# A change to a kernel

A Trainium2 kernel in raw Bass. Each change is traced through the code before it is run; then its result is given, and at the end why.

## The inputs

From the reference program:

~~~python
D_MODEL = 1024
BATCH = 1
SEQ = 256
DEPTH = 2
GRID_W = 64
CTX_LEN = 256
N_MIXERS = 3
D_FF = 2816
N_MOD = 9
EPS = 1e-6
SSD_D_INNER = 2 * D_MODEL
SSD_HEAD_DIM = 64
SSD_N_HEADS = SSD_D_INNER // SSD_HEAD_DIM
SSD_N_GROUPS = 4
SSD_D_STATE = 128
SSD_CONV_W = 5
SSD_CHUNK = 128
SSD_GN = SSD_N_GROUPS * SSD_D_STATE
SSD_CONV_DIM = SSD_D_INNER + 2 * SSD_GN
SSD_IN_DIM = SSD_D_INNER + SSD_CONV_DIM + 2 * SSD_N_HEADS
POOL_WINDOWS = (2, 4, 8, 16)
POOL_GROUPS = 4
POOL_GROUP_DIM = D_MODEL // POOL_GROUPS
HY_ORDER = 2
HY_SHORT_W = 3
HY_EMB_DIM = 33
HY_BANDS = (HY_EMB_DIM - 1) // 2
HY_FILTER_HIDDEN = 64
HY_MAX_DECAY = math.log(1e-2) / 0.3
HY_MIN_DECAY = math.log(1e-2) / 1.5
D_MIX = D_MODEL
HEAD_DIM = 64
N_Q_HEADS = 8
N_KV_HEADS = 2
GQA_GROUP = N_Q_HEADS // N_KV_HEADS
D_ATTN = N_Q_HEADS * HEAD_DIM
D_KV = N_KV_HEADS * HEAD_DIM
WINDOW = 128
ATT_BLOCK = 128
N_BUCKETS = 32
MAX_DISTANCE = 128
D_CONV = D_MIX // 4
CONV_WIDTH = 3
D_SGU = D_MIX // 4
SGU_GROUPS = 4
def setup_inputs(seed=0):
    out = dict(first_inputs(seed))
    for name, value in second_inputs(seed + 1).items():
        if name != "x":
            out[name + "_2"] = value
    return out
def setup_inputs(seed=0):
    import zlib
    import numpy as np
    out = dict(_drawn_inputs(seed))
    spreads = {}
    factors = {'ctx': 3.204,
     'ssd_conv_b': 5.695,
     'ssd_d': 4.73,
     'ssd_norm_g': 3.448,
     'pool_b': 6.861,
     'norm1_g_2': 5.423,
     'norm2_g_2': 8.0,
     'q_norm_g_2': 8.0,
     'k_norm_g_2': 8.0,
     'attn_sink_2': 7.869,
     'sgu_b_2': 8.0,
     'out_norm_g_2': 6.158}
    for name, (base, spread) in spreads.items():
        noise = np.random.default_rng([zlib.crc32(name.encode()), seed]).standard_normal(out[name].shape)
        drawn = base * np.exp(spread * noise) if base else spread * noise
        out[name] = __import__('jax').numpy.asarray(drawn.astype(out[name].dtype))
    for name, factor in factors.items():
        out[name] = (out[name] * factor).astype(out[name].dtype)
    return out
~~~

## The kernel

This version passes the check below. Parts that the changes do not touch are left out, as marked.

~~~python
from contextlib import ExitStack
import concourse.bass as bass
from concourse import mybir
F32 = mybir.dt.float32
U32 = mybir.dt.uint32
ACT = mybir.ActivationFunctionType
ALU = mybir.AluOpType
AX_X = mybir.AxisListType.X
P = 128
D = 1024
KB = D // P
T = 256
TT = T // P
# ... lines 14 to 16 left out
RING = 6
TILE = 2048
H, HD, G, N = 32, 64, 4, 128
D_INNER = H * HD
XB = D_INNER // P
CONV_W = 5
Q = 128
NCH = T // Q
# ... lines 25 to 27 left out
PH, TOPK, KEYS = 8, 16, 128
PICKS = PH * TOPK
# ... lines 30 to 37 left out
def consumed(stage, i):
    return BASE[stage] + i + 1
ADA = [("ada_w", 0, 3, 6, 0, 2), ("ada_w", 1, 0, 6, 0, 0), ("ada_w", 1, 6, 3, 0, 0), ("w_ada2", 0, 0, 6, 2, 0), ("w_ada2", 1, 0, 6, 2, 0)]
# ... lines 41 to 57 left out
def program(nc, A, stop=None):
    ctx = ExitStack()
    with ctx:
# ... lines 61 to 65 left out
        hT = sb("hT", [P, KB, T])
        u = sb("u", [P, KB, T])
        sq = sb("sq", [P, KB, T])
# ... lines 69 to 73 left out
        ones = sb("ones", [P, P])
# ... lines 75 to 82 left out
        mod0c = sb("mod0c", [P, 72])
# ... lines 84 to 93 left out
        arena = sb("arena", [P, AREA])
        psum = ctx.enter_context(nc.psum_tensor("psum", [P, 8, 512], F32))
        def at(off, *dims):
            n = 1
            for d in dims:
                n *= d
            assert off + n <= AREA, (off, dims)
            v = arena[:, off:off + n]
            if len(dims) == 1:
                return v
            names = "abcde"[:len(dims)]
            return v.rearrange(f"p ({' '.join(names)}) -> p {' '.join(names)}",
                               **{k: d for k, d in zip(names, dims)})
        def col(name, i, n=1):
            return cols[:, COLS[name][0] + i:COLS[name][0] + i + n]
# ... lines 109 to 111 left out
        asum = at(14336, 8, D)
        asum2 = at(22528, 3, D)
# ... lines 114 to 116 left out
        xtok = at(10240, NCH, D_INNER)
        btok = at(14336, NCH, G * N)
        xw = at(15360, 2, D_INNER)
        h_first = at(19456, 2, D_INNER)
# ... lines 121 to 129 stand in the diff
        diff = at(27544, NCH, 64)
        eal = at(27672, NCH, 64)
        wdt = at(27800, NCH, 64)
        dtw = at(25112, 3, T)[0:64]
        exp_a = sb("exp_a", [64, 1])
        cbm = at(25112, NCH, 2, 512)
        grstd = xw[:, 0, 0:1024].rearrange("p (a b) -> p a b", a=4)
# ... lines 137 to 148 left out
        AO = 3072
# ... lines 150 to 153 left out
        vtok = at(AO + 7936, TT, P)
        prob = at(AO + 8192, HEADS, T)
        probT = at(AO + 10240, HEADS, 2, P)
        small = at(AO + 12288, 8, HEADS)
        zpad = at(AO + 12352, 2, T + 2)
        cacc = at(AO + 12868, 2, T)
        vc = at(AO + 13380, 2, T)
        vrs = at(AO + 13892, 2, T)
        vntok = at(AO + 14404, TT, T)
        ors = at(AO + 14916, 3, T)
        gq8 = at(AO + 15684, 1)
# ... lines 165 to 174 stand in the diff
        PO = AO + 20480
        topv = at(PO, 16, TOPK)
        topf = at(PO + 256, 16, TOPK)
        dtop = at(PO + 512, 16, TOPK)
        bestv = at(PO + 768, PH, TOPK)
# ... lines 180 to 184 left out
        gate = at(PO + 1536, TT, PICKS)
        dots = at(PO + 1792, TT, PICKS)
        wexp = at(PO + 2048, TT, PICKS)
        dots16 = at(PO + 2304, TOPK)
        w16 = at(PO + 2320, TOPK)
        gsum = at(PO + 2336, 2, PH)
        gsub = at(PO + 2352, PH, TOPK)
        topi = sb("topi", [P, 16, TOPK], U32)
# ... lines 193 to 202 left out
        weights_consumed = sem("weights_consumed")
# ... lines 204 to 215 left out
        mods_ready = sem("mods_ready")
# ... lines 217 to 222 left out
        u_ready = sem("u_ready")
# ... lines 224 to 239 left out
        xw_ready = sem("xw_ready")
        state_done = sem("state_done")
        state_added = sem("state_added")
        cb_done = sem("cb_done")
        cbm_ready = sem("cbm_ready")
        xdt_ready = sem("xdt_ready")
        bc_done = sem("bc_done")
        seg_ready = sem("seg_ready")
        expseg_ready = sem("expseg_ready")
        expbc_ready = sem("expbc_ready")
        m_ready = sem("m_ready")
        eoff_ready = sem("eoff_ready")
        y_done = sem("y_done")
# ... lines 253 to 305 left out
        eidx_ready = sem("eidx_ready")
# ... lines 307 to 310 left out
        dots_saved = sem("dots_saved")
        dots_ready = sem("dots_ready")
# ... lines 313 to 318 left out
        NORMS = [
            (xT, col("norm_g", 0, 8), modcol(mod0, 0), modcol(mod0, 1), (x_in, 16), 1),
            (hT, col("norm_g", 0, 8), modcol(mod0c, 0), modcol(mod0c, 1), (h_in_sem, 16), 1),
# ... lines 322 to 335 left out
        FFN_GATE = [modcol(mod0, 2), modcol(mod0c, 2), modcol(mod0, 8), modcol(mod1, 2), modcol(mod1, 8)]
        FFN_DST = [xT, hT, xT, xT, xT]
        def u_done(n):
            return 8 * (n if n <= FINAL else n - 1)
        def place(h):
            return (h % 2) * (HEADS // 2) + h // 2
        def bank(b, off=0, n=512):
            return psum[:, b, off:off + n]
        def h_state(d, second):
            if not second:
                return h_first[:, d, :]
# ... lines 347 to 352 stand in the diff
            loaded = [0]
            def load(src, a, b):
                n = loaded[0]
                loaded[0] += 1
                if n >= RING:
                    sp.wait_ge(weights_consumed, n - RING + 1)
# ... lines 359 to 366 left out
            def load_ffn(n, l, f):
# ... lines 368 to 376 left out
                name, layer, group, count, _, _ = ADA[n]
                ada = rows_of(A[name][layer])
                if n == 2:
                    sp.wait_ge(weights_consumed, consumed("ssd_out", 7))
# ... lines 381 to 383 left out
                first = loaded[0]
                with sp.Fori(0, (FFN_ITERS - 3) // 2, 1) as it:
                    for j in range(6):
                        slot = (first + j) % RING
                        sp.wait_ge(weights_consumed, it * 6 + (first + j - RING + 1))
# ... lines 389 to 394 left out
                        sp.dma_start(dst, src).then_inc(weights_in[slot], 16)
                        if j < count:
                            sp.wait_ge(ada_step, it * ADA_STEPS[n] + (ADA_BASE[n] - ADA_STEPS[n] + ada_last(n, j)))
# ... lines 398 to 428 left out
        def _(pe):
            taken = [0]
# ... lines 431 to 435 left out
            def mm(out, lhsT, rhs, start, stop, shared=False):
                return nc.tensor.matmul(out, lhsT, rhs, start=start, stop=stop, skip_group_check=shared)
            def transpose(out, in_):
                return nc.tensor.transpose(out, in_, ident[0:in_.shape[0], 0:in_.shape[0]])
            def ada_rows(groups):
                for g in groups:
                    for i in range(4):
                        w = tile().rearrange("p (k n) -> p k n", k=2)
                        for k in range(2):
                            for half in range(2):
                                ins = mm(psum[0:2, 2 * g + half, :], silu_c[:, 2 * i + k, 0:2], w[:, k, half * 512:(half + 1) * 512],
                                         i == 0 and k == 0, i == 3 and k == 1)
                        ins.then_inc(weights_consumed, 1)
# ... lines 449 to 453 left out
            def ada_sums(n):
                count = ADA[n][3] + ADA[n][5]
# ... lines 456 to 467 stand in the diff
            def ffn(n):
                base = n * FFN_ITERS
                src = u
                def half(w, out):
                    w = w.rearrange("p (k n) -> p k n", k=KB)
                    for b in range(2):
                        for k in range(KB):
                            ins = mm(out[:, b * T:(b + 1) * T], w[:, k, b * P:(b + 1) * P], src[:, k, :], k == 0, k == KB - 1)
                    ins.then_inc(weights_consumed, 1)
                def down(w, s, first, last):
                    w = w.rearrange("p (f n) -> p f n", f=2)
                    for f in range(2):
                        for d in range(KB):
                            ins = mm(bank(d // 2, (d % 2) * T, T), w[:, f, d * P:(d + 1) * P],
                                     hid[:, s, f * T:(f + 1) * T], first and f == 0 and d % 2 == 0, last and f == 1, True)
                    ins.then_inc(weights_consumed, 1)
                def slot(i):
                    return wring[:, i % RING, :]
# ... lines 486 to 492 stand in the diff
                down(tile(), 0, True, False)
# ... lines 494 to 497 left out
                w0 = taken[0]
                with pe.Fori(0, (FFN_ITERS - 3) // 2, 1) as it:
                    for j in range(2):
                        for k in range(3):
                            i = w0 + 3 * j + k
                            if k == 2:
                                pe.wait_ge(hid_ready, it * 2 + (base + 3 + j))
                            pe.wait_ge(weights_in[i % RING], it * 16 + 16 * (i // RING + 1))
# ... lines 506 to 512 left out
            def project(stage, i, count, evicted, before, src, kb, width):
# ... lines 514 to 516 left out
                for b in range((width + P - 1) // P):
                    m = min(P, width - b * P)
                    for k in range(kb):
                        ins = mm(psum[0:m, i % 4, b * T:(b + 1) * T], w[:, k, b * P:b * P + m], src[:, k, :],
                                 k == 0, k == kb - 1)
                ins.then_inc(weights_consumed, 1)
# ... lines 523 to 525 left out
            ada_rows((0, 1))
            norm_sums(0)
# ... lines 528 to 537 stand in the diff
                n = 21 if lat else 11
                for i in range(n):
# ... lines 540 to 563 left out
            def ssd_states(k, c):
                pe.wait_ge(xw_ready, k + 1)
                if k == 0:
                    pe.wait_ge(proj_evicted, 11)
                elif k == 4:
# ... lines 569 to 572 left out
                    pe.wait_ge(tok_evicted, 10 if k == 0 else 20)
                for g in range(G):
# ... lines 575 to 581 stand in the diff
                ssd_states(k, first_chunk(d) if i == 0 else 1 - first_chunk(d))
            norm_sums(3)
# ... lines 584 to 588 left out
            for c in range(NCH):
                for g in range(G):
                    ins = mm(bank(4 + c, g * P, P), xbc[:, 16 + g, c * P:c * P + P], xbc[:, 20 + g, c * P:c * P + P],
                             True, True)
            ins.then_inc(cb_done, 1)
# ... lines 594 to 607 stand in the diff
                c, jb, d = BATCHES[b]
                pe.wait_ge(m_ready, b + 1)
                pe.wait_ge(eoff_ready, b + 1)
                pe.wait_ge(xdt_ready, 2 * c + d + 1)
                t = c * 8 + jb
                if d == 0 and t >= 2:
                    pe.wait_ge(y_evicted, t - 1)
                state = h_state(d, c != first_chunk(d))
# ... lines 616 to 628 stand in the diff
            for g in range(G):
                for k in range(4):
                    ins = mm(bank(g // 2, (g % 2) * T, T), ones[:], z[:, 4 * g + k, :], k == 0, k == 3)
# ... lines 632 to 636 left out
            norm_sums(4)
            ffn(2)
# ... lines 639 to 647 stand in the diff
            for g in range(4):
                for b in range(2):
                    for k in range(2):
                        ins = mm(bank(g, b * T, T), w[:, g, k, b * P:(b + 1) * P], pooled[:, 2 * g + k, :], k == 0, k == 1)
            ins.then_inc(weights_consumed, 1)
            norm_sums(7)
            ffn(4)
            norm_sums(FINAL)
            pe.wait_ge(std_ready, FINAL + 1)
            ada_sums(4)
# ... lines 658 to 661 left out
            for l in range(2):
                norm_sums(9 + 2 * l)
                pe.wait_ge(u_ready, u_done(10 + 2 * l))
# ... lines 665 to 736 left out
                pe.wait_ge(u_ready, u_done(11 + 2 * l))
# ... lines 738 to 751 left out
                ins.then_inc(weights_consumed, 1)
# ... lines 753 to 759 left out
        def _(act):
            def f(out, in_, fn, **kw):
                return nc.scalar.activation(out, in_, fn, **kw)
            act.dma_start(xT[:], A["xT"]).then_inc(x_in, 16)
            act.dma_start(hT[:], A["hT"]).then_inc(h_in_sem, 16)
            act.dma_start(rowp[:], A["sgu_b"]).then_inc(rows_in, 16)
            act.dma_start(sink[:], A["sink"].unsqueeze(0).to_broadcast([P, 2, HEADS])).then_inc(rows_in, 16)
            act.wait_ge(cols_in, 16)
            f(silu_c[:, :, 0], col("c", 0, 8), ACT.Silu).then_inc(silu_c_ready, 1)
            f(silu_c[:, :, 1], col("c_ctx", 0, 8), ACT.Silu).then_inc(silu_c_ready, 1)
            f(silu_c[:, :, 2], col("c2", 0, 8), ACT.Silu).then_inc(silu_c_ready, 1)
            f(exp_a[:], cols[0:64, COLS["a_log"][0]:COLS["a_log"][0] + 1], ACT.Exp).then_inc(act_step, 1)
            def norm(n):
                src, _, shift, _, (ready, value), _ = NORMS[n]
                act.wait_ge(ready, value)
                if n:
                    act.wait_ge(ms_ready, n)
                f(sq[:], src[:], ACT.Square).then_inc(sq_ready, 1)
                act.wait_ge(ms_ready, n + 1)
                f(std[:], bank(7, 0, T), ACT.Sqrt, scale=1.0 / D, bias=eps[:, 0:1]).then_inc(std_ready, 1)
                if n == FINAL:
                    return
                for k in range(KB):
                    act.wait_ge(un_ready, u_done(n) + k + 1)
                    f(u[:, k, :], u[:, k, :], ACT.Identity, bias=shift[:, k:k + 1]).then_inc(u_ready, 1)
            def ffn(n):
                base = n * FFN_ITERS
                name = f"ffn{n}"
                def silu(i, wait_tile, wait_hid):
                    act.wait_ge(weights_consumed, wait_tile)
# ... lines 790 to 803 left out
            def ssd_project(lat):
                name = "proj_lat" if lat else "proj_ctx"
                act.wait_ge(weights_consumed, consumed(name, 0))
# ... lines 807 to 815 left out
                for i in range(nconv):
                    t = 10 * lat + i
                    act.wait_ge(weights_consumed, consumed(name, 1 + i))
# ... lines 819 to 822 left out
                    if i == 0:
                        act.wait_ge(negabs_ready, lat + 1)
                        f(dtw[:, 0, :], dtw[:, 0, :], ACT.Exp).then_inc(expabs_ready, 1)
# ... lines 826 to 828 left out
                for i in range(8 if lat else 0):
                    act.wait_ge(weights_consumed, consumed(name, 13 + i))
# ... lines 831 to 833 left out
                f(diff[:], diff[:], ACT.Exp).then_inc(decay_ready, 1)
                f(eal[:], bank(6, 384, 128).rearrange("p (a b) -> p a b", a=NCH), ACT.Exp).then_inc(decay_ready, 1)
            norm(2)
            ssd_project(0)
            norm(3)
# ... lines 839 to 849 stand in the diff
            f(grstd, psum[:, 0:2, :].rearrange("p a (b c) -> p (a b) c", b=2), ACT.Sqrt, scale=1.0 / 512, bias=eps[:, 0:1]) \
                .then_inc(gstd_ready, 1)
            norm(4)
            ffn(2)
            norm(5)
            ffn(3)
            norm(6)
            norm(7)
            ffn(4)
            norm(FINAL)
            act.wait_ge(bias_in, 16)
            for l in range(2):
                norm(9 + 2 * l)
                for i in range(8):
                    act.wait_ge(weights_consumed, consumed(f"w_in{l}", i))
                    f(proj[:, 2 * i:2 * i + 2, :], bank(i % 4).rearrange("p (a b) -> p a b", a=2), ACT.Identity) \
                        .then_inc(win_evicted, 1)
                    if i == 2:
                        act.wait_ge(win_evicted, 8 * l + 3)
                        f(sq[:, 0:5, :], proj[:, 0:5, :], ACT.Square).then_inc(qksq_ready, 1)
# ... lines 870 to 877 left out
                for n in range(TT):
# ... lines 879 to 886 left out
                    f(small[:, 3, :], small[:, 3, :], ACT.Exp).then_inc(pexp_ready, 1)
                act.wait_ge(heads_ready, 2 * l + 2)
                act.wait_ge(pv_evicted, 2 * l + 2)
                f(sq[:], merged, ACT.Square).then_inc(osq_ready, 1)
# ... lines 891 to 894 left out
                norm(10 + 2 * l)
                for i in range(8):
                    act.wait_ge(weights_consumed, consumed(f"wq{l}", i))
                    f(qT[:, 2 * i:2 * i + 2, :], bank(i % 4).rearrange("p (a b) -> p a b", a=2), ACT.Identity) \
                        .then_inc(wq_evicted, 1)
                for t in range(TT):
                    if t == 0:
# ... lines 902 to 908 stand in the diff
                    f(gsub, gsub, ACT.Exp).then_inc(gexp_ready, 1)
                for t in range(TT):
                    act.wait_ge(dots_ready, 2 * l + t + 1)
                    f(wexp[:, t, :], dots[:, t, :], ACT.Gelu).then_inc(gelu_ready, 1)
        @block.vector
        def _(dve):
            steps = [0]
            v = nc.vector
            def tick(ins):
                ins.then_inc(dve_step, 1)
                steps[0] += 1
                return ins
            def settle():
                dve.wait_ge(dve_step, steps[0])
            def tt(out, a, b, op):
                return v.tensor_tensor(out, a, b, op)
            def stt(out, a, s, b, op0, op1):
                return v.scalar_tensor_tensor(out=out, in0=a, scalar=s, in1=b, op0=op0, op1=op1)
            def ts(out, a, s1, s2=None, op0=ALU.mult, op1=None):
                return v.tensor_scalar(out, a, s1, s2, op0, op1) if op1 is not None else v.tensor_scalar(out, a, s1, None, op0)
# ... lines 929 to 933 left out
            v.memset(gsum[0:1, 0, 0:1], 0.0).then_inc(rows_free, SLOTS)
            v.memset(gsum[0:1, 0, 1:2], 0.0).then_inc(ada_step, ADA_FREE)
            def mods_first(groups, n):
                for g in groups:
                    dve.wait_ge(weights_consumed, consumed("ada0", 4 * g + 3))
# ... lines 939 to 942 left out
                tick(tt(mod0[:, lo:hi], ps[:, lo:hi, 0], col("ada_b0", lo, hi - lo), ALU.add))
                tt(mod0c[:, lo:hi], ps[:, lo:hi, 1], col("ada_b0", lo, hi - lo), ALU.add).then_inc(mods_ready, 1)
            def mods(n):
                name, layer, group, count, _, also = ADA[n]
# ... lines 947 to 954 stand in the diff
                dve.wait_ge(ready, value)
                if n == FINAL:
                    dve.wait_ge(std_ready, n + 1)
                    dve.wait_ge(ms_ready, n + 1)
                    tick(v.reciprocal(rstd[:], std[:]))
                    settle()
                    for k in range(KB):
                        ins = stt(xT[:, k, :], xT[:, k, :], col("final_g", k), rstd[:], ALU.mult, ALU.mult)
                    ins.then_inc(x_ready, 1)
                    return
                dve.wait_ge(mods_ready, mods_count)
                tick(stt(gscale[:, n, :], scale, 1.0, g, ALU.add, ALU.mult))
                dve.wait_ge(std_ready, n + 1)
                tick(v.reciprocal(rstd[:], std[:]))
                settle()
                if n == 3:
                    dve.wait_ge(weights_consumed, consumed("proj_ctx", 10))
                for k in range(KB):
                    stt(u[:, k, :], src[:, k, :], gscale[:, n, k:k + 1], rstd[:], ALU.mult, ALU.mult).then_inc(un_ready, 1)
            def ffn(n):
                base = n * FFN_ITERS
                name = f"ffn{n}"
                def product(i, wait_tile, wait_silu, wait_down):
                    dve.wait_ge(weights_consumed, wait_tile)
                    dve.wait_ge(silu_ready, wait_silu)
                    tt(hid[:, i % 2, :], sg[:, i % 2, :], bank(6 + i % 2), ALU.mult).then_inc(hid_ready, 1)
                if n == 0:
                    dve.wait_ge(mods_ready, 2)
                tick(ts(hgate[:, n, :], FFN_GATE[n], 0.5))
                _, _, _, count, vec, also = ADA[n]
# ... lines 985 to 993 left out
                with dve.Fori(0, ADA_TURNS, 1) as it:
                    dve.wait_ge(ada_step, it * ADA_STEPS[n] + ADA_BASE[n])
                    v.tensor_copy(cpair[:], silu_c[:, bass.ds(it * 2, 2), :]).then_inc(cpair_set, 1)
                    dve.wait_ge(cpair_set, it + (ADA_TURNS * n + 1))
                    for j in range(2):
                        product(3 + j, it * 6 + consumed(name, 9 + 3 * j), it * 2 + (base + 4 + j), None)
                        for t in range(3 * j, min(3 * j + 3, count)):
                            dve.wait_ge(ada_in[t], it * 16 + 16 * (slot_uses[t] + 1))
                            for k in range(2):
                                for which in range(1 + (t < also)):
                                    if k and not which:
                                        dve.wait_ge(ada_step, it * ADA_STEPS[n] + (ADA_BASE[n] + ada_last(n, t) - 1 - (t < also)))
# ... lines 1006 to 1008 left out
                dve.wait_ge(weights_consumed, consumed(name, 32))
# ... lines 1010 to 1015 left out
            mods_first((0, 1), 1)
# ... lines 1017 to 1027 stand in the diff
            def softplus(lat):
                val, dt, a = dt64[:, 0, :], dt64[:, 1, :], dt64[:, 2, :]
# ... lines 1030 to 1036 left out
                tick(ts(r, e, 2.0, op0=ALU.add))
# ... lines 1038 to 1055 left out
                ts(a, dt, exp_a[:, 0:1], -1.0, ALU.mult, ALU.mult).then_inc(dt_ready, 1)
# ... lines 1057 to 1082 left out
            def sums(lat):
# ... lines 1084 to 1086 left out
                v.tensor_copy(da_tok.rearrange("p a b -> p (a b)"), bank(6, 0, 256)).then_inc(da_evicted, 1)
# ... lines 1088 to 1092 left out
                tt(diff, tot, acum, ALU.subtract).then_inc(diff_ready, 1)
            def tokens(lat):
                sums(lat)
                for i in range(10):
                    g, c = i // 2, i % 2
                    dve.wait_ge(tok_done, 10 * lat + i + 1)
                    dst = xtok[:, c, 512 * g:512 * g + 512] if g < 4 else btok[:, c, :]
                    v.tensor_copy(dst, bank(4 + i % 2)).then_inc(tok_evicted, 1)
                dve.wait_ge(decay_ready, 2 * lat + 2)
                dve.wait_ge(tok_evicted, 10 * lat + 10)
# ... lines 1103 to 1110 stand in the diff
            psum_state = psum[:, 0:4, :].rearrange("p a b -> p (a b)")
# ... lines 1112 to 1118 stand in the diff
                dve.wait_ge(state_done, k + 1)
                if first:
# ... lines 1121 to 1130 left out
            norm(3)
# ... lines 1132 to 1135 left out
                    dve.wait_ge(ms_ready, 4)
                states(4 + d, d, first_chunk(d), h_state(d, True), h_first[:, d, :], False)
# ... lines 1138 to 1162 stand in the diff
                dve.wait_ge(y_done, b + 1)
                for j in range(2):
                    blk = 2 * jb + j
# ... lines 1166 to 1186 stand in the diff
            tt(xbc[:, 8:16, :], xbc[:, 8:16, :], z[:, 8:16, :], ALU.mult).then_inc(gated_ready, 1)
            dve.wait_ge(gstd_ready, 1)
            tick(v.reciprocal(grstd, grstd))
            settle()
            for k in range(XB):
                ins = stt(xbc[:, k, :], xbc[:, k, :], col("ssd_ng", k), grstd[:, k // 4, :], ALU.mult, ALU.mult)
            ins.then_inc(gnorm_ready, 1)
            for i in range(8):
                dve.wait_ge(weights_consumed, consumed("ssd_out", i))
# ... lines 1196 to 1199 left out
            norm(4)
            ffn(2)
            norm(5)
# ... lines 1203 to 1210 stand in the diff
            for g in range(4):
                ug = u[:, 2 * g:2 * g + 2, :].rearrange("p a (r c) -> p (a r) c", r=4)
# ... lines 1213 to 1241 left out
                of = o.rearrange("p a r c -> p a (r c)")
                tick(tt(of, of, rcnt[:, g:g + 1, :].to_broadcast([P, 2, T]), ALU.mult))
# ... lines 1244 to 1249 stand in the diff
            settle()
            for k in range(KB):
                ins = stt(xT[:, k, :], pooled[:, k, :], mod1[:, 40 + k:41 + k], xT[:, k, :], ALU.mult, ALU.add)
            ins.then_inc(x_ready, 1)
            norm(7)
            ffn(4)
            norm(FINAL)
            mods(4)
# ... lines 1258 to 1260 left out
            tt(sgw.rearrange("p a g t -> p (a g) t"), sgw.rearrange("p a g t -> p (a g) t"),
               tri[:, :].unsqueeze(1).to_broadcast([P, 8, P]), ALU.mult).then_inc(sgw_ready, 1)
            def top16(vals, idx, src, spare, n):
                for i in range(n):
                    ins = v.max(out=vals[:, i, 0:8], in_=src[:, i, :])
                tick(ins)
                settle()
                for i in range(n):
                    v.max_index(out=idx[:, i, 0:8], in_max=vals[:, i, 0:8], in_values=src[:, i, :])
                    ins = v.match_replace(out=spare[:, i, :], in_to_replace=vals[:, i, 0:8], in_values=src[:, i, :], imm_value=-3.0e38)
                tick(ins)
                settle()
                for i in range(n):
                    ins = v.max(out=vals[:, i, 8:16], in_=spare[:, i, :])
                tick(ins)
                settle()
                for i in range(n):
                    ins = v.max_index(out=idx[:, i, 8:16], in_max=vals[:, i, 8:16], in_values=spare[:, i, :])
                tick(ins)
                settle()
            def attend(l):
# ... lines 1282 to 1351 left out
                v.memset(gsum[:, 0, :], 0.0).then_inc(heads_ready, 1)
# ... lines 1353 to 1356 left out
                for k in range(8):
                    g = 0 if k < 4 else 1 + (k - 4) // 2
                    ins = stt(merged[:, k, :], merged[:, k, :], col("out_g", 8 * l + k), ors[:, g, :], ALU.mult, ALU.mult)
                ins.then_inc(merged_ready, 1)
                for i in range(4):
                    dve.wait_ge(weights_consumed, consumed(f"w_out{l}", i))
                    for b in range(2):
# ... lines 1364 to 1372 stand in the diff
                        tv[:, :, 1, :].unsqueeze(2).to_broadcast([P, PH, TOPK, TOPK]), ALU.add))
# ... lines 1374 to 1379 stand in the diff
                settle()
                geb = ge.rearrange("p (a m) -> p a m", m=TOPK)
                ge4 = ge.rearrange("p (h k m) -> p h k m", h=PH, k=TOPK)
                tmpb = tmp.rearrange("p (a m) -> p a m", m=TOPK)
                tmp4 = tmp.rearrange("p (h k m) -> p h k m", h=PH, k=TOPK)
                dt4 = dtop.rearrange("p (h two) m -> p h two m", two=2)
                for half, (where, found) in enumerate(((posf, e1), (jrem, e2))):
                    tick(tt(geb, where.unsqueeze(2).to_broadcast([P, PICKS, TOPK]),
                            thr[:, half:half + 1, :].to_broadcast([P, PICKS, TOPK]), ALU.is_ge))
                    settle()
                    if half == 0:
                        tick(v.tensor_reduce(isum, geb, AX_X, ALU.add))
                    tick(tt(tmp4, ge4, dt4[:, :, half, :].unsqueeze(2).to_broadcast([P, PH, TOPK, TOPK]), ALU.mult))
                    settle()
                    tick(v.tensor_reduce(found, tmpb, AX_X, ALU.add))
                    if half == 0:
                        tick(stt(jrem, isum, -float(TOPK), posf, ALU.mult, ALU.add))
                    settle()
                tick(stt(e1, e1, float(KEYS), e2, ALU.mult, ALU.add))
                settle()
                v.tensor_copy(eidx[:, t, :], e1).then_inc(eidx_ready, 1)
                dve.wait_ge(gexp_ready, 2 * l + t + 1)
                tick(v.tensor_reduce(gsum[:, 0, :], gsub, AX_X, ALU.add))
                settle()
                tick(v.reciprocal(gsum[:, 1, :], gsum[:, 0, :]))
                settle()
# ... lines 1406 to 1422 stand in the diff
                tick(tt(wexp[:, t, :], wexp[:, t, :], gate[:, t, :], ALU.mult))
                tick(v.memset(yacc, 0.0))
                settle()
                with dve.Fori(0, PH, 1) as it:
                    v.tensor_copy(w16, wexp[:, t, bass.ds(it * TOPK, TOPK)]).then_inc(dots_saved, 1)
                    dve.wait_ge(dots_saved, it + (32 * l + 16 + 8 * t + 1))
                    for j in range(TOPK):
                        dve.wait_ge(row_in[j], it * 16 + 16 * (head0 + 1))
                        dve.wait_ge(rows_free, it * TOPK + (SLOTS + TOPK * head0 + j - 1))
                        stt(yacc[:, j % 2, :], rows[:, j, :], w16[:, j:j + 1], yacc[:, j % 2, :], ALU.mult, ALU.add) \
                            .then_inc(rows_free, 1)
                    dve.wait_ge(rows_free, it * TOPK + (SLOTS + TOPK * (head0 + 1)))
                tt(ytok[:, t, :], yacc[:, 0, :], yacc[:, 1, :], ALU.add).then_inc(ytok_ready, 1)
                dve.wait_ge(ytok_ready, 2 * l + t + 1)
            for l in range(2):
                norm(9 + 2 * l)
                attend(l)
# ... lines 1440 to 1449 stand in the diff
                    dve.wait_ge(yt_done, 2 * l + t + 1)
                    for k in range(KB):
# ... lines 1452 to 1455 left out
        def _(pool):
# ... lines 1457 to 1462 left out
            each(g.memset(ones[:], 1.0))
# ... lines 1464 to 1468 left out
            for i, (step, base) in enumerate(((TOPK, 0), (1, -TOPK))):
                each(g.iota(thr[:, i, :], pattern=[[step, TOPK]], base=base, channel_multiplier=0,
                            allow_small_or_imprecise_dtypes=True))
            each(g.memset(gate_in[:], 0.0))
# ... lines 1473 to 1479 stand in the diff
            pool.dma_start(rcnt, A["rcnt"].unsqueeze(0).to_broadcast([P, 4, T])).then_inc(rcnt_in, 16)
            pool.wait_ge(x_ready, 7)
# ... lines 1482 to 1486 left out
            pool.wait_ge(brow_out, 16)
# ... lines 1488 to 1494 stand in the diff
                        for q in range(4):
                            n = head0 * 4 + hh * 4 + q
                            pool.wait_ge(gate_passed, it * 8 + (n + 1))
                            pool.wait_ge(stage_set, it * 2 + (head0 + hh + 1))
                            pool.wait_ge(rows_free, it * (2 * TOPK) + ((head0 + hh) * TOPK + 4 * q + 4))
                            g.tensor_tensor(gate_out[:], gate_in[:], gate_in[:], ALU.add).then_inc(gate_passed, 1)
                            for j in range(4 * q, 4 * q + 4):
                                pool.indirect_dma_start(out=rows[:, j, :], out_offset=None, in_=A[table],
                                                        in_offset=bass.IndirectOffsetOnAxis(ap=istage[:, hh, j:j + 1], axis=0)) \
# ... lines 1504 to 1512 left out
    I = {k: np.asarray(v) for k, v in inputs.items()}
# ... lines 1514 to 1568 left out
~~~

## The check

Each version is built for the chip and then run in the instruction-level simulator with its race detector on. The run must end, and the outputs must be finite and agree with the reference within bounds. A version can fail by a data race, a semaphore race, a deadlock, NaN or inf, wrong values, a read of memory that it has not written, or a refusal by the build. The simulator fills memory that was never written with NaN and refuses most reads of bytes that still belong to an earlier tile.

## Change 1, to the kernel above

~~~diff
--- before.py
+++ after.py
@@ -121,9 +121,9 @@
         h_second = u[:, :, :].rearrange("p a b -> p (a b)")
         h_second_b = sq[:, :, :].rearrange("p a b -> p (a b)")
         raw = at(23552, 3, 2, T + CONV_W - 1)
-        decay = at(23552, 2, 512)
+        decay = at(23552, 3, 512)
         hflat = hT[:, :, :].rearrange("p a b -> p (a b)")
-        eoff = hflat[:, 0:1024].rearrange("p (a b) -> p a b", a=2)
+        eoff = hflat[:, 0:1536].rearrange("p (a b) -> p a b", a=3)
         dt64 = hflat[0:64, 1024:2048].rearrange("p (a b) -> p a b", a=4)
         da_tok = at(27160, 4, 64)
         acum = at(27416, NCH, 64)
@@ -165,10 +165,10 @@
         vsq = at(AO + 15700, 2, T)
         rows = at(AO, SLOTS, D)
         qT = at(AO, 16, T)
-        score = at(AO + 4096, TT, 16, KEYS)
-        rep = at(AO + 8192, 16, KEYS)
-        cand = at(AO + 10240, PH, TOPK, TOPK)
-        rep2 = at(AO + 12288, PH, TOPK * TOPK)
+        score = [at(AO + 4096, 16, KEYS), u[:, :, :].rearrange("p a b -> p (a b)").rearrange("p (a b) -> p a b", a=16)]
+        rep = sq[:, :, :].rearrange("p a b -> p (a b)").rearrange("p (a b) -> p a b", a=16)
+        rep2 = sq[:, :, :]
+        cand = hT[:, :, :].rearrange("p h (a b) -> p h a b", a=TOPK)
         h2tok = at(AO + 16384, TT, D)
         yacc = at(AO + 18432, 2, D)
         ytok = h2tok
@@ -347,6 +347,10 @@
             return h_second if d == 0 else h_second_b
         def first_chunk(d):
             return 0 if d == 0 else 1
+        def xdt(c, d):
+            return xw[:, d, :] if c == 0 else xtok[:, d, :]
+        ADA_BANK = (5, 5, 5, 6, 7)
+        BC_BANK = (0, 1, 4)
         block = ctx.enter_context(nc.Block())
         @block.sync
         def _(sp):
@@ -456,12 +460,12 @@
                 pe.wait_ge(ada_step, ADA_BASE[n + 1])
                 for a in range(count):
                     for b in range(KB):
-                        ins = mm(bank(7, KB * a + b, 1), (asum2 if n == 2 else asum)[:, a, b * P:(b + 1) * P], ones[:, 0:1], True, True)
+                        ins = mm(bank(ADA_BANK[n], KB * a + b, 1), (asum2 if n == 2 else asum)[:, a, b * P:(b + 1) * P], ones[:, 0:1], True, True)
                 ins.then_inc(ada_summed, 1)
             def norm_sums(n):
                 pe.wait_ge(sq_ready, n + 1)
-                if n in (1, 2, 7, 9):
-                    pe.wait_ge(mods_ready, {1: 3, 2: 4, 7: 6, 9: 7}[n])
+                if n == 9:
+                    pe.wait_ge(mods_ready, 7)
                 for k in range(KB):
                     ins = mm(bank(7, 0, T), ones[:], sq[:, k, :], k == 0, k == KB - 1)
                 ins.then_inc(ms_ready, 1)
@@ -486,7 +490,8 @@
                 pe.wait_ge(u_ready, u_done(FFN_NORM[n] + 1))
                 half(tile(), bank(4))
                 half(tile(), bank(6))
-                first = taken[0]
+                if n in (1, 4):
+                    pe.wait_ge(mods_ready, {1: 3, 4: 6}[n])
                 half(tile(), bank(5))
                 half(tile(), bank(7))
                 pe.wait_ge(hid_ready, base + 1)
@@ -528,10 +533,9 @@
             ada_rows((2,))
             pe.wait_ge(mods_ready, 2)
             ffn(0)
+            norm_sums(1)
             ada_sums(0)
-            norm_sums(1)
             ffn(1)
-            ada_sums(1)
             def ssd_project(lat):
                 stage = "proj_lat" if lat else "proj_ctx"
                 pe.wait_ge(u_ready, u_done(4 if lat else 3))
@@ -575,7 +579,9 @@
                     ins = mm(bank(g), btok[:, c, g * N:(g + 1) * N], xw[:, k % 2, g * 512:(g + 1) * 512], True, True)
                 ins.then_inc(state_done, 1)
             norm_sums(2)
+            ada_sums(1)
             ssd_project(0)
+            pe.wait_ge(mods_ready, 4)
             ssd_tokens(0)
             for k in range(4):
                 d, i = k // 2, k % 2
@@ -594,14 +600,16 @@
             BATCHES = [(c, jb, d) for c in range(NCH) for jb in range(H // 4) for d in range(2)]
             def running_sums(b):
                 c, jb, d = BATCHES[b]
-                if b < 2:
+                if b < 3:
                     pe.wait_ge(state_added, 6)
+                    if b == 2:
+                        pe.wait_ge(cbm_ready, 2)
                 else:
-                    pe.wait_ge(seg_ready, b - 1)
-                    pe.wait_ge(expbc_ready, b - 1)
+                    pe.wait_ge(seg_ready, b - 2)
+                    pe.wait_ge(expbc_ready, b - 2)
                 for i in range(4):
                     h = 32 * d + 4 * jb + i
-                    ins = mm(bank(b % 2, i * P, P), da_tok[:, 2 + c, h:h + 1].to_broadcast([P, P]),
+                    ins = mm(bank(BC_BANK[b % 3], i * P, P), da_tok[:, 2 + c, h:h + 1].to_broadcast([P, P]),
                              (tri, trisuf)[d][:], True, True)
                 ins.then_inc(bc_done, 1)
             def outputs(b):
@@ -616,13 +624,14 @@
                 for i in range(4):
                     h = 4 * jb + i
                     out = psum[64 * (h % 2):64 * (h % 2) + 64, 2 + t % 2, (i // 2) * P:(i // 2 + 1) * P]
-                    mm(out, xw[:, d, h * HD:(h + 1) * HD], decay[:, b % 2, i * P:(i + 1) * P], d == 0 and i < 2, False, True)
-                    ins = mm(out, state[:, h * HD:(h + 1) * HD], eoff[:, b % 2, i * P:(i + 1) * P], False, d == 1, True)
+                    mm(out, xdt(c, d)[:, h * HD:(h + 1) * HD], decay[:, b % 3, i * P:(i + 1) * P], d == 0 and i < 2, False, True)
+                    ins = mm(out, state[:, h * HD:(h + 1) * HD], eoff[:, b % 3, i * P:(i + 1) * P], False, d == 1, True)
                 ins.then_inc(y_done, 1)
             running_sums(0)
+            running_sums(1)
             for b in range(len(BATCHES)):
-                if b + 1 < len(BATCHES):
-                    running_sums(b + 1)
+                if b + 2 < len(BATCHES):
+                    running_sums(b + 2)
                 outputs(b)
             pe.wait_ge(y_evicted, 16)
             pe.wait_ge(gsq_ready, 1)
@@ -639,9 +648,7 @@
             norm_sums(5)
             ffn(3)
             norm_sums(6)
-            pe.wait_ge(u_ready, u_done(7))
             ada_sums(2)
-            pe.wait_ge(mods_ready, 5)
             ada_sums(3)
             w = tile().rearrange("p (g k n) -> p g k n", g=4, k=2)
             pe.wait_ge(pooled_ready, 4)
@@ -839,11 +846,11 @@
             ssd_project(1)
             for b in range(NCH * (H // 4) * 2):
                 act.wait_ge(bc_done, b + 1)
-                if b >= 2:
-                    act.wait_ge(y_done, b - 1)
+                if b >= 3:
+                    act.wait_ge(y_done, b - 2)
                 act.wait_ge(seg_ready, b + 1)
-                f(eoff[:, b % 2, :], bank(b % 2), ACT.Exp).then_inc(expbc_ready, 1)
-                f(decay[:, b % 2, :], decay[:, b % 2, :], ACT.Exp).then_inc(expseg_ready, 1)
+                f(eoff[:, b % 3, :], bank(BC_BANK[b % 3]), ACT.Exp).then_inc(expbc_ready, 1)
+                f(decay[:, b % 3, :], decay[:, b % 3, :], ACT.Exp).then_inc(expseg_ready, 1)
             act.wait_ge(gated_ready, 2)
             f(z[:], xbc[:, 0:XB, :], ACT.Square).then_inc(gsq_ready, 1)
             act.wait_ge(gms_ready, 1)
@@ -902,7 +909,7 @@
                         act.wait_ge(keys_done, l + 1)
                     else:
                         act.wait_ge(weights_consumed, consumed(f"keys{l}", 0))
-                    f(score[:, t].rearrange("p a b -> p (a b)"),
+                    f(score[t].rearrange("p a b -> p (a b)"),
                       psum[:, 4 * t:4 * t + 4, :].rearrange("p a b -> p (a b)"), ACT.Identity).then_inc(score_ready, 1)
                 for t in range(TT):
                     act.wait_ge(gsub_ready, 2 * l + t + 1)
@@ -947,8 +954,8 @@
                 out, b = {"ada_w": ((mod0, mod1)[layer][:], f"ada_b{layer}"), "w_ada2": (mod2[:, layer, :], f"ada_b2_{layer}")}[name]
                 dve.wait_ge(ada_summed, n + 1)
                 if also:
-                    tick(tt(mod0c[:, KB * group:KB * (group + also)], bank(7, KB * count, KB * also), col(b, KB * group, KB * also), ALU.add))
-                tt(out[:, KB * group:KB * (group + count)], bank(7, 0, KB * count), col(b, KB * group, KB * count), ALU.add) \
+                    tick(tt(mod0c[:, KB * group:KB * (group + also)], bank(ADA_BANK[n], KB * count, KB * also), col(b, KB * group, KB * also), ALU.add))
+                tt(out[:, KB * group:KB * (group + count)], bank(ADA_BANK[n], 0, KB * count), col(b, KB * group, KB * count), ALU.add) \
                     .then_inc(mods_ready, 1)
             def norm(n):
                 src, g, _, scale, (ready, value), mods_count = NORMS[n]
@@ -1017,11 +1024,11 @@
             norm(0)
             mods_first((2,), 2)
             ffn(0)
+            norm(1)
             mods(0)
-            norm(1)
             ffn(1)
+            norm(2)
             mods(1)
-            norm(2)
             tick(v.memset(raw[:, :, :, 0:2], 0.0))
             tick(v.memset(raw[:, :, :, 2 + T:], 0.0))
             settle()
@@ -1103,8 +1110,8 @@
                 dve.wait_ge(da_evicted, lat + 1)
                 tick(tt(wdt, diff, da_tok[:, 0:2, :], ALU.mult))
                 settle()
-            def weigh(slot, c, w):
-                return tt(xw[:, slot, :].rearrange("p (h q) -> p h q", h=H), xtok[:, c, :].rearrange("p (h q) -> p h q", h=H),
+            def weigh(out, c, w):
+                return tt(out.rearrange("p (h q) -> p h q", h=H), xtok[:, c, :].rearrange("p (h q) -> p h q", h=H),
                           w.unsqueeze(2).to_broadcast([P, H, HD]), ALU.mult)
             def heads3(a):
                 return a.rearrange("p (h q) -> p h q", h=H)
@@ -1112,7 +1119,7 @@
             def states(k, d, c, dst, src, first):
                 if k >= 2:
                     dve.wait_ge(state_done, k - 1)
-                weigh(k % 2, c, wdt[:, c, 32 * d:32 * d + 32]).then_inc(xw_ready, 1)
+                weigh(xw[:, k % 2, :], c, wdt[:, c, 32 * d:32 * d + 32]).then_inc(xw_ready, 1)
                 if not first:
                     tick(tt(heads3(dst), heads3(src), eal[:, c, 32 * d:32 * d + 32].unsqueeze(2).to_broadcast([P, H, HD]), ALU.mult))
                     settle()
@@ -1138,25 +1145,25 @@
             dve.wait_ge(cb_done, 1)
             for c in range(NCH):
                 for d, m in enumerate((tri, trisuf)):
-                    tick(tt(cbm[:, c, d, :].rearrange("p (g l) -> p g l", g=G), bank(4 + c).rearrange("p (g l) -> p g l", g=G),
-                            m[:, :].unsqueeze(1).to_broadcast([P, G, P]), ALU.mult))
-            settle()
+                    tt(cbm[:, c, d, :].rearrange("p (g l) -> p g l", g=G), bank(4 + c).rearrange("p (g l) -> p g l", g=G),
+                       m[:, :].unsqueeze(1).to_broadcast([P, G, P]), ALU.mult).then_inc(cbm_ready, 1)
+            dve.wait_ge(cbm_ready, 4)
             BATCHES = [(c, jb, d) for c in range(NCH) for jb in range(H // 4) for d in range(2)]
             def segments(b):
                 c, jb, d = BATCHES[b]
                 dve.wait_ge(bc_done, b + 1)
-                if b >= 2:
-                    dve.wait_ge(y_done, b - 1)
+                if b >= 3:
+                    dve.wait_ge(y_done, b - 2)
                 for i in range(4):
                     h = 32 * d + 4 * jb + i
-                    ins = ts(decay[:, b % 2, i * P:(i + 1) * P], bank(b % 2, i * P, P), acum[:, c, h:h + 1], 0.0,
+                    ins = ts(decay[:, b % 3, i * P:(i + 1) * P], bank(BC_BANK[b % 3], i * P, P), acum[:, c, h:h + 1], 0.0,
                              ALU.subtract, ALU.min)
                 ins.then_inc(seg_ready, 1)
             def weights(b):
                 c, jb, d = BATCHES[b]
                 dve.wait_ge(expseg_ready, b + 1)
                 g = jb // 2
-                tt(decay[:, b % 2, :].rearrange("p (i l) -> p i l", i=4), decay[:, b % 2, :].rearrange("p (i l) -> p i l", i=4),
+                tt(decay[:, b % 3, :].rearrange("p (i l) -> p i l", i=4), decay[:, b % 3, :].rearrange("p (i l) -> p i l", i=4),
                    cbm[:, c, d, g * P:(g + 1) * P].unsqueeze(1).to_broadcast([P, 4, P]), ALU.mult).then_inc(m_ready, 1)
             def skip(b):
                 c, jb, d = BATCHES[b]
@@ -1166,21 +1173,21 @@
                     y = xbc[:, blk, c * P:(c + 1) * P]
                     ins = stt(y, y, col("ssd_d", blk), bank(2 + (c * 8 + jb) % 2, j * P, P), ALU.mult, ALU.add)
                 ins.then_inc(y_evicted, 1)
-            for b, (c, jb, d) in enumerate(BATCHES):
-                if jb == 0:
-                    if c == 0:
-                        dve.wait_ge(state_done, 6)
-                    elif d == 0:
-                        weights(b - 1)
-                        skip(b - 1)
-                        dve.wait_ge(y_done, 16)
-                    weigh(d, c, da_tok[:, c, 32 * d:32 * d + 32]).then_inc(xdt_ready, 1)
+            dve.wait_ge(state_done, 6)
+            for c in range(NCH):
+                for d in range(2):
+                    if c:
+                        dve.wait_ge(xdt_ready, 2 * c + d)
+                    weigh(xdt(c, d), c, da_tok[:, c, 32 * d:32 * d + 32]).then_inc(xdt_ready, 1)
+            for b in range(len(BATCHES)):
                 segments(b)
-                if b not in (0, 16):
-                    weights(b - 1)
-                if b >= 2 and b != 17 and BATCHES[b - 2][2] == 1:
-                    skip(b - 2)
+                if b >= 3 and BATCHES[b - 3][2] == 1:
+                    skip(b - 3)
+                if b >= 2:
+                    weights(b - 2)
+            weights(30)
             weights(31)
+            skip(29)
             skip(31)
             dve.wait_ge(y_evicted, 16)
             tt(xbc[:, 0:8, :], xbc[:, 0:8, :], z[:, 0:8, :], ALU.mult).then_inc(gated_ready, 1)
@@ -1203,8 +1210,6 @@
             ffn(3)
             norm(6)
             dve.wait_ge(u_ready, u_done(7))
-            mods(2)
-            mods(3)
             dve.wait_ge(rcnt_in, 16)
             tick(v.memset(vpad, 0.0))
             settle()
@@ -1244,6 +1249,8 @@
                 settle()
                 tt(pooled[:, 2 * g:2 * g + 2, :], of, u[:, 2 * g:2 * g + 2, :], ALU.subtract).then_inc(pooled_ready, 1)
                 dve.wait_ge(pooled_ready, g + 1)
+            mods(2)
+            mods(3)
             dve.wait_ge(weights_consumed, consumed("pool", 0))
             for k in range(KB):
                 tick(ts(pooled[:, k, :], bank(k // 2, (k % 2) * T, T), col("pool_b", k), col("pool_scale", k), ALU.add, ALU.mult))
@@ -1364,9 +1371,9 @@
                         k = 2 * i + b
                         ins = stt(xT[:, k, :], bank(i, b * T, T), mod2[:, l, 16 + k:17 + k], xT[:, k, :], ALU.mult, ALU.add)
                 ins.then_inc(x_ready, 1)
-            def choose(l, t):
+            def candidates(l, t):
                 dve.wait_ge(score_ready, 2 * l + t + 1)
-                top16(topv, topi, score[:, t], rep, 16)
+                top16(topv, topi, score[t], rep, 16)
                 tick(v.tensor_copy(topf, topi[:]))
                 tv = topv.rearrange("p (h two) k -> p h two k", two=2)
                 tick(tt(cand, tv[:, :, 0, :].unsqueeze(3).to_broadcast([P, PH, TOPK, TOPK]),
@@ -1374,6 +1381,8 @@
                 settle()
                 tick(v.tensor_copy(dtop[:, :, 0:1], topf[:, :, 0:1]))
                 tick(tt(dtop[:, :, 1:], topf[:, :, 1:], topf[:, :, 0:TOPK - 1], ALU.subtract))
+                settle()
+            def choose(l, t):
                 top16(bestv, posi[:].rearrange("p (h k) -> p h k", h=PH), cand.rearrange("p h a b -> p h (a b)"), rep2, PH)
                 tt(gsub, bestv, bestv[:, :, 0:1].to_broadcast([P, PH, TOPK]), ALU.subtract).then_inc(gsub_ready, 1)
                 tick(v.tensor_copy(posf, posi[:]))
@@ -1406,17 +1415,18 @@
                 tick(tt(gate[:, t, :].rearrange("p (h k) -> p h k", h=PH), gsub,
                         gsum[:, 1, :].unsqueeze(2).to_broadcast([P, PH, TOPK]), ALU.mult))
                 settle()
-            def expert_dots(l, t):
-                head0 = 32 * l + 8 * t
-                with dve.Fori(0, PH, 1) as it:
+            def expert_dots(l, t, first, last):
+                head0 = 32 * l + 8 * t + first
+                with dve.Fori(0, last - first, 1) as it:
                     for j in range(TOPK):
                         dve.wait_ge(row_in[j], it * 16 + 16 * (head0 + 1))
                         v.tensor_tensor_reduce(out=rows[:, j, :], in0=rows[:, j, :], in1=h2tok[:, t, :], scale=1.0, scalar=0.0,
                                                op0=ALU.mult, op1=ALU.add, accum_out=dots16[:, j:j + 1]).then_inc(rows_free, 1)
                     dve.wait_ge(rows_free, it * TOPK + (SLOTS + TOPK * (head0 + 1)))
-                    v.tensor_copy(dots[:, t, bass.ds(it * TOPK, TOPK)], dots16).then_inc(dots_saved, 1)
-                    dve.wait_ge(dots_saved, it + (32 * l + 8 * t + 1))
-                v.memset(gsum[:, 0, :], 0.0).then_inc(dots_ready, 1)
+                    v.tensor_copy(dots[:, t, bass.ds(it * TOPK + first * TOPK, TOPK)], dots16).then_inc(dots_saved, 1)
+                    dve.wait_ge(dots_saved, it + (head0 + 1))
+                if last == PH:
+                    v.memset(gsum[:, 0, :], 0.0).then_inc(dots_ready, 1)
             def expert_sum(l, t):
                 head0 = 32 * l + 16 + 8 * t
                 dve.wait_ge(gelu_ready, 2 * l + t + 1)
@@ -1440,10 +1450,13 @@
                 norm(10 + 2 * l)
                 dve.wait_ge(h2t_done, l + 1)
                 v.tensor_copy(h2tok.rearrange("p a b -> p (a b)"), psum[:, 4:8, :].rearrange("p a b -> p (a b)")).then_inc(h2t_ready, 1)
-                for t in range(TT):
-                    choose(l, t)
-                for t in range(TT):
-                    expert_dots(l, t)
+                candidates(l, 0)
+                choose(l, 0)
+                candidates(l, 1)
+                expert_dots(l, 0, 0, PH // 2)
+                choose(l, 1)
+                expert_dots(l, 0, PH // 2, PH)
+                expert_dots(l, 1, 0, PH)
                 for t in range(TT):
                     expert_sum(l, t)
                 for t in range(TT):
@@ -1473,7 +1486,7 @@
             for b in range(NCH * (H // 4) * 2):
                 c, jb = b // 16, (b // 2) % 8
                 pool.wait_ge(expbc_ready, b + 1)
-                e = eoff[:, b % 2, :].rearrange("p (i l) -> p i l", i=4)
+                e = eoff[:, b % 3, :].rearrange("p (i l) -> p i l", i=4)
                 g.tensor_tensor(e, e, xbc[:, 20 + jb // 2, c * P:(c + 1) * P].unsqueeze(1).to_broadcast([P, 4, P]), ALU.mult) \
                     .then_inc(eoff_ready, 1)
             pool.wait_ge(x_ready, 4)
@@ -1488,7 +1501,7 @@
             pool.dma_start(bias_t, bass.AP(A["bias_scratch"].tensor, 0, [[1, P], [BSTEP, HEADS], [1, T]])).then_inc(bias_in, 16)
             def gather(l, table, t, phase):
                 head0 = 32 * l + 8 * phase
-                pool.wait_ge(eidx_ready, 2 * l + 2)
+                pool.wait_ge(eidx_ready, 2 * l + t + 1)
                 with pool.Fori(0, PH // 2, 1) as it:
                     for hh in range(2):
                         g.tensor_copy(istage[:, hh, :], eidx[:, t, bass.ds(it * (2 * TOPK) + hh * TOPK, TOPK)]).then_inc(stage_set, 1)
~~~

### Trace

1. Hunks in the diff's order.
 - Layout: `decay` and `eoff` go to three slots, so `eoff` now covers `hflat[:, 0:1536]`.
 - Layout: `score` becomes a list (arena AO+4096, and `u`). `rep` and `rep2` move to `sq`, `cand` to `hT`.
 - Helpers: `xdt`, `ADA_BANK` (5,5,5,6,7), `BC_BANK` (0,1,4).
 - PE: `ada_sums` banks; norm waits dropped for 1, 2, 7; `ffn` gains `mods_ready` for n 1 and 4, loses `first`; ada order moved; `running_sums` lookahead two; `ada_sums(2)` loses the `u_ready` wait.
 - ACT: mod-3 slots, `score[t]`.
 - DVE: mods moved, `weigh` takes an output, `cbm_ready` counted, new batch loop, mods(2)/(3) after pooling, `choose` split, `expert_dots` by ranges.
 - Pool: `eoff` mod 3; `gather` waits `eidx_ready` at `2 * l + t + 1` instead of `2 * l + 2`.

2. Space. `decay` is 23552 + 1536 = 25088, below `cbm` at 25112. `u`, `sq` and `hT` each hold 8·256 = 2048 elements, as `score[1]` (16·128), `rep`, `rep2` (8·256) and `cand` (8·16·16) need. Shapes agree with `top16`.

3. `eoff` slot 2 is hflat 1024:1536, over `dt64` rows 0 and 1. Its first write is at b = 2, after `bc_done` 3, which needs `state_added` 6. The dt values have by then gone through PE into `da_tok`, which feeds the states, so this overlap is ordered.

4. Three-slot pipeline by hand.
 - PE issues running sums 0, 1, then 2 before outputs(0). b = 2 writes bank 4, which held `cb` for c = 0; `cbm_ready` ≥ 2 means both reads of bank 4 are done.
 - At b = 3, `seg_ready` ≥ 1 and `expbc_ready` ≥ 1 free bank 0.
 - DVE does segments(b), skip(b-3) for odd b-3, weights(b-2). outputs(0) needs weights(0), issued in iteration 2 after segments(2), which needs running_sums(2), already issued.
 - Middle, b = 16 (t = 8): outputs waits `y_evicted` 7, i.e. skip(13), made in iteration 16 before weights(14). No cycle.
 - End: outputs(30) needs 14 evictions, the last skip(27) in iteration 30. weights(30), weights(31), skip(29), skip(31) close the list at 16 skips.
 - Slot reuse: segments(3) and ACT's `eoff` both wait `y_done` 1. The pipeline is sound.

5. `xdt`: is xtok overwritten too early? c = 0 fills `xw` after `state_done` 6. (1,0) writes `xtok[:,0]` after `xdt_ready` 2, when its last reads have finished. (1,1) scales `xtok[:,1]` in place after `xdt_ready` 3. The PE wait `2 * c + d + 1` matches.

6. Ada banks.
 - `ada_sums(0)` writes bank 5 after ffn(0)'s products are consumed; `mods(0)` reads it; ffn(1) writes bank 5 only after `mods_ready` 3.
 - `ada_sums(1)` writes bank 5; `ssd_project` stays on `i % 4`, and `mods_ready` 4 precedes tokens on banks 4 and 5.
 - `ada_sums(3)` uses bank 6, and ffn(4) writes bank 6 before its `mods_ready` 6 wait. It first waits for `u_ready` of norm 7, whose DVE work is issued after mods(3), so the read comes first.
 - `ada_sums(4)` keeps bank 7 with the n = 9 wait.
 - norm(2)'s `mods_count` is in lines left out; its context modulation comes from mods(0), so 3 is the value needed.

7. Moving mods(2)/(3) lets `vpad` and `pooled` writes run beside PE reads of `asum`/`asum2`. Their offsets are left out, so no finding rests on them. The other uses of the removed `first` would also be in left-out lines.

8. `score[1]` in `u`: ACT writes it after `weights_consumed` of `keys`. PE writes complete in program order, and its last printed consumers of `u` in the layer precede the keys, if h2t precedes them: banks 4 to 7 are shared by h2t and `score` t = 1. `sq` is free, since norm's sums ended before `std_ready`; its DVE uses are separated by `settle()`.

9. `expert_dots` ranges: first = 4 gives head0 = 32l + 8t + 4; it = 0 stores at dots 64, waits `dots_saved` 32l + 8t + 5. Consistent with the earlier four. `dots_ready` rises once per t.

10. `gather`: with t = 0 it now starts after the first `eidx_ready` of the layer. It fills `rows = at(AO, SLOTS, D)`. Rows 0 to 3 are AO to AO+4096, exactly `qT = at(AO, 16, T)`. Rows 4 and 5 cover `score[0]`, already read by DVE. Question: have all reads of `qT` ended?

11. Chain behind `eidx_ready` 2l+1: DVE's `candidates(l, 0)` waits `score_ready` 2l+1; ACT gave that after `act.wait_ge(keys_done, l + 1)`. Only the t = 1 eviction waits `weights_consumed` for `keys{l}`, so the key products for t = 1 finish later than `keys_done`, and they read `qT`. (PE's key lines themselves are left out; the two separate ACT waits show the split.)

12. Does some other wait cover it? In `choose`, `eidx_ready` is incremented before `dve.wait_ge(gexp_ready, 2 * l + t + 1)`, so ACT's t = 1 eviction is not implied through `gexp_ready`. `h2t_done` precedes the t = 1 keys. The first `rows_free` waits, 4 to 16, are met by the initial `SLOTS` at l = 0. `gate_passed` and `stage_set` are Pool's own. The old value 2l+2 implied `score_ready` 2l+2 and hence the end of the keys; the new one does not.

13. So for l = 0, t = 0 the row DMAs may write AO..AO+4096 while nothing orders PE's t = 1 reads of `qT` before them. In time the top-16 work is long and the values would come out right, but no semaphore carries the order. The Trainium skill's architecture page says engines run in parallel and synchronize only through semaphores.

14. Weighing: the pipeline, banks and counters hold; places 7 are unseen. The one fault on printed lines is the unordered `qT` read against the gather's writes, a data race a happens-before detector would report. Doubt remains because PE's key lines and Pool's tail are not printed. Forecast: a data race.

Verdict before the run: it fails with a data race (chance of passing: 39 in 100).

### Result

The version failed with a data race.

~~~text
RaceCondition: Single-core race (core 0)
WRITE(arena) without proper synchronization with prior op READ(arena) which is PE instruction #4675, but this WRITE is only synchronized with PE instructions through #4674. The current op is SDMA packets on SWDGE queue 0 (qPoolDynamic) engines 0,1,2,3,4,5,6,7,8,9,10,11,12,13,14,15 (#6 on engine 0).
Prior Instruction I-4711 :  PE Matmult out=[dt.float32@psum_set+2048:[[4096, 128], [1, 128]]] in=[dt.float32@wring_set+8192:[[12288, 128], [1, 128]], dt.float32@arena_set+3200:[[27930, 128], [1, 128]]] start_tensor_calc=True stop_tensor_calc=True tile_size=(128, 128) tile_position=(0, 0) 
Current Instruction I-9671 :  PL DMACopy out=[dt.float32@arena_set+3072:[[27930, 128], [1, 1024]]] in=[dt.float32@in_peer_down0_set:[[1024, 16384], [1, 1024]], dt.uint32@istage_set:[[32, 128], [1, 1]], R[Pool_last_index_9669]] queue=qPoolDynamic mode=Copy oob_is_err=True cce_op=AluOpType.bypass single_packet=False ant_dge_precooked=False  update:S[row_in0]+=16
~~~

## Trying a fix

Steps 10 to 13 found it: the WRITE at arena 3072 is `rows` slot 0; the READ at 3200 is PE #4675 on `qT`'s second token half, synchronized only through #4674. `gather` needs the t = 1 key products finished, which `score_ready` at `2 * l + 2` carries.

~~~diff
--- before.py
+++ after.py
@@ -1503,4 +1503,5 @@
                 head0 = 32 * l + 8 * phase
                 pool.wait_ge(eidx_ready, 2 * l + t + 1)
+                pool.wait_ge(score_ready, 2 * l + 2)
                 with pool.Fori(0, PH // 2, 1) as it:
                     for hh in range(2):
~~~

ACT raises `score_ready` to `2 * l + 2` only after `weights_consumed` for `keys{l}`, so every read of `qT` precedes the row writes, while the early `eidx_ready` count stays. That eviction needs nothing from the gather, so no cycle appears, and ACT alone raises the count in order. What remains is a second fault behind the first: the new order of `choose` and `expert_dots`, or the left-out tail of Pool. The printed counts there agree. Chance of passing: 85 in 100.

The patched version passed the check.

The run confirms that the race is gone and no second fault shows; it was not run on a chip. The patch cures the fault. That `score_ready` at `2 * l + 2` covers every read of `qT` rests on left-out PE lines. It gives up overlap with ACT's t = 1 eviction, slightly more than `qT` needs, but keeps the start before the second selection. The other hunks had no run alone.

## Why change 1 failed

A gather may overwrite a buffer only when its waits, directly or through a chain of others, place it after every earlier reader on another engine. Before the change, the wait for both selections implied the t = 1 score eviction and so the end of the keys. The rule comes from the Trainium skill's big-picture page: engines synchronize only through semaphores. A chip has the same missing order, so a bad value is possible there; it was not run on one.

The trace in hindsight. Steps 10 to 13 decided it and hold: the first `eidx_ready` of a layer vouches only for the t = 0 keys. Recounted: 25088 below 25112, 16 skips, `skip(13)` as the seventh eviction, `dots_saved` 32l + 8t + 5, rows 0 to 3 together 4096 elements, 1024 each. Step 7 on the offsets of `vpad` and `pooled` (its "Their" holds for these two only, since `asum` and `asum2` are printed at 14336 and 22528), steps 8 and 12 on h2t before the keys and step 11 on PE's key lines rested on left-out lines. The failing result bears out step 11; the patched version's pass shows that steps 7 and 8 hid no fault that the check reports.

To carry over. When a wait for all selections is narrowed to one so that a gather starts early, check every buffer overlaid by the gather's destination: the wider wait may also have been the only proof that another engine had finished reading it.
